# A change to a kernel

A Trainium2 kernel in raw Bass. Each change is traced through the code before it is run; then its result is given, and at the end why.

## The inputs

From the reference program:

~~~python
D_MODEL = 1024
BATCH = 1
SEQ = 1024
DEPTH = 1
DEC_BATCH = 1
DEC_SEQ = 256
PAST_LEN = 128
HEAD_DIM = 64
N_HEADS = 8
N_KV_HEADS = 2
GQ = N_HEADS // N_KV_HEADS
Q_DIM = N_HEADS * HEAD_DIM
KV_DIM = N_KV_HEADS * HEAD_DIM
WINDOW = 128
BLK = 128
N_BUCKETS = 32
MAX_DISTANCE = 128
D_INNER = 1024
SSD_HEAD_DIM = 64
N_SSD_HEADS = D_INNER // SSD_HEAD_DIM
N_SSD_GROUPS = 2
HPG = N_SSD_HEADS // N_SSD_GROUPS
D_STATE = 64
CHUNK = 128
CONV_WIDTH = 5
CONV_PAD = CONV_WIDTH // 2
BC_DIM = N_SSD_GROUPS * D_STATE
CONV_DIM = D_INNER + 2 * BC_DIM
N_EGROUPS = 4
EXPERTS_PER_GROUP = 4
N_EXPERTS = N_EGROUPS * EXPERTS_PER_GROUP
TOP_K_INNER = 2
D_EXPERT = 256
PLE_DIM = 256
EPS = 1e-6
SPLIT_SIZES = [Q_DIM, KV_DIM, KV_DIM, D_INNER, CONV_DIM, N_SSD_HEADS, N_SSD_HEADS, D_MODEL, D_MODEL]
IN_COLS = int(sum(SPLIT_SIZES))
SPLITS = [int(s) for s in np.cumsum(SPLIT_SIZES)[:-1]]
kernel_name = "hybrid_swa_ssd_hmoe_encoder"
~~~

The reference program's inputs, by name, type and shape:

~~~text
x_prompt: float32 [1, 1024, 1024]
x_sample: float32 [1, 256, 1024]
p_prompt: float32 [1, 1, 1024, 256]
p_sample: float32 [1, 1, 256, 256]
g_mix: float32 [1, 1024]
w_in: float32 [1, 1024, 5152]
rel_bias: float32 [32, 8]
attn_sink: float32 [1, 8]
w_attn_out: float32 [1, 512, 1024]
conv_w: float32 [1, 5, 1280]
conv_b: float32 [1, 1280]
a_log_f: float32 [1, 16]
a_log_b: float32 [1, 16]
dt_bias_f: float32 [1, 16]
dt_bias_b: float32 [1, 16]
d_skip: float32 [1, 16]
ssd_norm_g: float32 [1, 1024]
w_ssd_out: float32 [1, 1024, 1024]
w_out: float32 [1, 1024, 1024]
g_ffn: float32 [1, 1024]
router_g: float32 [1, 1024, 4]
router_g_b: float32 [1, 4]
router_e: float32 [1, 1024, 16]
router_e_b: float32 [1, 16]
w_gate_up: float32 [1, 16, 1024, 512]
w_down: float32 [1, 16, 256, 1024]
g_ple: float32 [1, 1024]
w_ple_gate: float32 [1, 1024, 1024]
w_ple_proj: float32 [1, 256, 1024]
g_final: float32 [1024]
~~~

## The kernel

This version passes the check below. Parts that the changes do not touch are left out, as marked.

~~~python
from contextlib import ExitStack
import numpy as np
import concourse.bass as bass
from concourse import mybir
F32 = mybir.dt.float32
F32R = mybir.dt.float32r
I32 = mybir.dt.int32
U32 = mybir.dt.uint32
ALU = mybir.AluOpType
ACT = mybir.ActivationFunctionType
AX = mybir.AxisListType
ds = bass.ds
P = 128
D = 1024
SEQS = (1024, 256)
T = sum(SEQS)
NT = T // P
# ... lines 18 to 25 left out
N_BUCKETS = 32
QB = SEQS[0] // P
N_SSD = 16
SSD_HEAD = 64
HPG = 8
# ... lines 31 to 34 left out
N_EXP = 16
F = 256
NB = (2 * T - N_EXP) // P + N_EXP
NBLK = NB + 1 - NB % 2
# ... lines 39 to 54 left out
def host_constants():
# ... lines 56 to 70 left out
    half, exact = N_BUCKETS // 2, N_BUCKETS // 4
# ... lines 72 to 84 left out
    def at(self, name, shape, dtype, offset):
        return self.nc.alloc_sbuf_tensor_at(name, shape, dtype, offset=offset)
    def sems(self, ctx, *names):
        made = [self.nc.alloc_semaphore(n) for n in names]
        self.used.extend(made)
        return made
# ... lines 91 to 95 left out
O_CONST = 16512
O_KEEP = O_CONST + 3872
O_W = O_KEEP + 4256
O_SSD = O_W + 9 * 4096
O_R1 = O_W + 12 * 4096
O_R2 = O_R1 + 20 * 4096
O_ST = O_R2 + 11 * 4096
O_X = O_ST + 20000
def weight_ring(k, tag):
    raw = k.at(f"wraw_{tag}", [P, 2, 1024], F32, O_W)
    hi = k.at(f"whi_{tag}", [P, 2, 1024], F32R, O_W + 2 * 4096)
    lo = k.at(f"wlo_{tag}", [P, 2, 1024], F32R, O_W + 4 * 4096)
    return raw, hi, lo
def split_pair(k, tag, ktiles=KT, offset=O_R1):
    hi = k.at(f"hi_{tag}", [P, ktiles, T], F32R, offset)
    lo = k.at(f"lo_{tag}", [P, ktiles, T], F32R, offset + ktiles * T * 4)
# ... lines 112 to 119 left out
class ResidentUnits:
    def __init__(self, k, tag, base, more, n_units=8, offset=O_W, slots=None, early=None):
        self.k, self.base, self.n, self.early = k, base, n_units, early
        at = slots or [offset + 4096 * j for j in range(12)] + list(more)
        self.raw = [k.at(f"{tag}_raw{n}", [P, 1024], F32, at[2 * n]) for n in range(n_units)]
        self.lo = [k.at(f"{tag}_lo{n}", [P, 1024], F32R, at[2 * n]) for n in range(n_units)]
        self.hi = [k.at(f"{tag}_hi{n}", [P, 1024], F32R, at[2 * n + 1]) for n in range(n_units)]
        self.w_in = k.sems(None, *(f"{tag}_w_in{n}" for n in range(n_units)))
# ... lines 128 to 139 left out
    def split_hi(self, act, n):
        act.wait_ge(self.w_in[n], 16)
        act.activation(self.hi[n][:, :], self.raw[n][:, :], ACT.Copy).then_inc(self.w_hi, 1)
    def split_lo(self, eng, n):
        eng.wait_ge(self.w_hi, n + 1)
        eng.tensor_tensor(self.lo[n][:, :], self.raw[n][:, :], self.hi[n][:, :].bitcast(F32), ALU.subtract
                          ).then_inc(self.low_part(n)[0], 1)
# ... lines 147 to 183 left out
def stage_project_conv(k, ctx, block, hi, lo, ring, project_z):
    nc, d = k.nc, k.d
    if True:
        raw, whi, wlo = ring
# ... lines 188 to 193 left out
        w_in = k.sems(ctx, "xbc_w_in0", "xbc_w_in1")
        w_hi, w_lo, mm_done, padded, conv_step, conv_read, silu_done, turned, tok_copied = k.sems(
# ... lines 196 to 244 left out
        def _(act):
            def split(c, s, n):
                act.wait_ge(w_in[s], 16 * n)
                act.wait_ge(mm_done, c + 1)
                act.activation(whi[:, s, :], raw[:, s, :], ACT.Copy).then_inc(w_hi, 1)
# ... lines 250 to 459 left out
        for bank, at, mask, rhs in ((0, 0, C_GT, f), (0, 160, C_LT, b), (1, 0, C_ONE, q.dta[:, :, :])):
# ... lines 461 to 483 left out
class States:
# ... lines 485 to 493 left out
        self.part = k.at("sst_part", [P, 512], F32, o_w + 8704)
# ... lines 495 to 526 left out
    def carry(self, dve, s):
# ... lines 528 to 530 left out
        for g in range(2):
            half, heads = slice(g * 512, (g + 1) * 512), slice(g * HPG, (g + 1) * HPG)
# ... lines 533 to 617 left out
def stage_project_rest(k, ctx, block, hi, lo, q, win, ring, xt_stored, ch_stored, early_copied, early_stored, first_lo, tok_copied):
    nc, d = k.nc, k.d
    n_tiles = 22 - EARLY
    if True:
        raw, whi, wlo = ring
# ... lines 623 to 629 left out
        w_in = k.sems(ctx, "rest_w_in0", "rest_w_in1")
        stored = k.sems(ctx, "rest_stored0", "rest_stored1")
        w_hi, w_lo, mm_done, copied = k.sems(ctx, "rest_w_hi", "rest_w_lo", "rest_mm", "rest_copied")
# ... lines 633 to 678 left out
        def _(act):
            act.sem_inc(copied, 2)
            act.preload_act_table_set("natural_log_exp_and_others")
            def split(c, s, n):
                act.wait_ge(w_in[s], 16 * n)
                act.wait_ge(mm_done, c + 1)
                act.activation(whi[:, s, :], raw[:, s, :], ACT.Copy).then_inc(w_hi, 1)
# ... lines 686 to 771 left out
def pe_token_tile(pe, out, hi, lo, t, w, c, ktiles=KT):
    for kk in range(ktiles):
        n, half = c * (ktiles // 2) + kk // 2, slice((kk % 2) * 512, (kk % 2) * 512 + 512)
# ... lines 775 to 780 left out
def stage_norm_project_z(k, ctx, block, hi, lo, load_next, split_next):
# ... lines 782 to 784 left out
    if True:
# ... lines 786 to 795 left out
        banks = ctx.enter_context(nc.psum_tensor("z_banks", [P, 3, 512], F32))
# ... lines 797 to 801 left out
        tile_done, silued, wd_in, wd_h, wd_l, dt_done, dt_copied, dt_turned, dt_kept, turned, hi_s, lo_s = k.sems(
# ... lines 803 to 840 left out
        def _(act):
# ... lines 842 to 848 left out
            def split(t):
                act.wait_ge(turned, t + 1)
                act.activation(of_tile(hi, t), tp, ACT.Copy).then_inc(hi_s, 1)
# ... lines 852 to 981 left out
def stage_attention(k, ctx, block, att_hi, att_lo, ring, win):
    nc, d = k.nc, k.d
    UNITS = 2 * NT
    if True:
# ... lines 986 to 1032 left out
        def _(pe):
# ... lines 1034 to 1044 left out
            def turn(u, i):
# ... lines 1046 to 1051 left out
                mm.then_inc(turned, 1)
# ... lines 1053 to 1093 left out
        def _(act):
# ... lines 1095 to 1100 left out
            def copy(u, i):
                j = 4 * u + i
                act.wait_ge(turned, j + 1)
                if j >= 4:
                    act.wait_ge(pv_done, j - 3)
                act.activation(pt[:, j % 4, :], tp[j % 2][:, 0:BAND], ACT.Copy).then_inc(pt_ready, 1)
            def split(n):
                act.wait_ge(att_turned, n + 1)
                act.activation(att_hi[:, :, n * P:(n + 1) * P], ap_[:, :, :], ACT.Copy).then_inc(att_hi_s, 1)
# ... lines 1110 to 1129 left out
        def _(dve):
            dve.tensor_scalar(nsink[:, :], sink[:, :], -1.0, None, ALU.mult).then_inc(sink_neg, 1)
            dve.wait_ge(sink_neg, 1)
            def stats(u):
                b, h = u % 3, u % 2
                dve.wait_ge(score_done, u + 1)
                if u >= 3:
                    dve.wait_ge(turned, 4 * (u - 2))
                dve.scalar_tensor_tensor(out=sc[:, b, :, :].rearrange("p (g m) n -> p g m n", g=N_KV),
                                         in0=sp_[:, :, 0:BAND].rearrange("p (g m) n -> p g m n", g=N_KV), scalar=HEAD ** -0.5,
                                         in1=k.bias[:, table(u // 2), :, :].rearrange("p (g h m) n -> p h g m n", g=N_KV, h=2)[:, h, :, :, :],
                                         op0=ALU.mult, op1=ALU.add).then_inc(scored, 1)
# ... lines 1142 to 1149 left out
                dve.tensor_tensor(pair(st[:, b, 2, :]), pair(st[:, b, 1, :]), of_unit(sink[:, :], h), ALU.add).then_inc(ready, 1)
            def scale(u):
# ... lines 1152 to 1154 left out
                dve.tensor_tensor(st[:, b, 5, :], pv[:, :, HEAD], st[:, b, 3, :], ALU.add).then_inc(pv_step, 1)
# ... lines 1156 to 1163 left out
            def rest(n):
                dve.wait_ge(att_hi_s, n + 1)
                dve.tensor_tensor(att_lo[:, :, n * P:(n + 1) * P], ap_[:, :, :], att_hi[:, :, n * P:(n + 1) * P].bitcast(F32),
                                  ALU.subtract).then_inc(att_lo_s, 1)
# ... lines 1168 to 1178 left out
def stage_out_att(k, ctx, block, hi, lo, ring, early, last_out, att_lo_s, att_turned, first_split):
    nc, d = k.nc, k.d
    UNITS = KT // 2
    raw, whi, wlo = ring
# ... lines 1183 to 1185 left out
    w_in = k.sems(ctx, "ao_w_in0", "ao_w_in1")
    g_in = k.sems(ctx, "ao_g_in0", "ao_g_in1")
    stored = k.sems(ctx, "ao_stored0", "ao_stored1")
    w_hi, w_lo, mm_done, sig, used = k.sems(ctx, *(f"ao_{n}" for n in ("w_hi", "w_lo", "mm", "sig", "used")))
    @block.sync
    def _(sp):
# ... lines 1192 to 1198 left out
        for c in range(KT):
            if c in (1, 3):
                u = 2 + c // 2
                sp.wait_ge(mm_done, c + 1)
                sp.dma_start(raw[:, u % 2, :], d["units"][U_AO + u]).then_inc(w_in[u % 2], 16)
# ... lines 1204 to 1210 left out
    def _(act):
        act.preload_act_table(ACT.Sigmoid)
        for c in range(KT):
            act.wait_ge(g_in[c % 2], 16 * (c // 2 + 1))
            act.activation(gate[c % 2][:, :], gate[c % 2][:, :], ACT.Sigmoid).then_inc(sig, 1)
            if c in (2, 4):
                u = c // 2 + 1
                act.wait_ge(w_in[u % 2], 16)
                act.activation(whi[:, u % 2, :], raw[:, u % 2, :], ACT.Copy).then_inc(w_hi, 1)
    @block.gpsimd
    def _(pool):
        for u in range(2, UNITS):
            pool.wait_ge(w_hi, u - 1)
            pool.tensor_tensor(wlo[:, u % 2, :], raw[:, u % 2, :], whi[:, u % 2, :].bitcast(F32), ALU.subtract).then_inc(w_lo, 1)
    @block.tensor
    def _(pe):
        def part(c, n):
# ... lines 1228 to 1241 left out
        for c in range(2):
            part(c, 2).then_inc(mm_done, 1)
        for c in range(2, KT):
            u = c // 2
            if u >= 2:
                pe.wait_ge(w_lo, u - 1)
# ... lines 1248 to 1263 left out
def stage_out_ssd(k, ctx, block, hi, lo, mixed, ring, y_lo_done, next_split, gain, out_w):
    nc, d = k.nc, k.d
    TOKENS = ((0, 512, 8), (512, 512, 16), (1024, 256, 20))
    if True:
        raw, whi, wlo = ring
# ... lines 1269 to 1272 left out
        w_in = k.sems(ctx, f"so_w_in0", f"so_w_in1")
        g_in = k.sems(ctx, f"so_g_in0", f"so_g_in1")
        w_scaled, w_hi, w_lo, mm_done, sig, used, prod_done, range_done, mixed_last = k.sems(
            ctx, *(f"so_{n}" for n in ("w_scaled", "w_hi", "w_lo", "mm", "sig", "used", "prod", "range", "mixed_last")))
        @block.sync
        def _(sp):
# ... lines 1279 to 1289 left out
            for u in range(2, KT):
                sp.wait_ge(mm_done, u - 1)
                sp.wait_ge(w_lo, max(u - 3, 0))
                sp.dma_start(raw[:, u % 2, :], d["units"][U_SO + u]).then_inc(w_in[u % 2], 16)
                load_gate(u)
            sp.wait_ge(w_lo, KT - 3)
            out_w.load_unit(sp, 2)
            sp.wait_ge(w_lo, KT - 2)
# ... lines 1298 to 1302 left out
        def _(act):
            act.preload_act_table(ACT.Sigmoid)
            for c in range(KT):
                act.wait_ge(g_in[c % 2], 32 * (c // 2 + 1))
                act.activation(gate[c % 2][:, :], gate[c % 2][:, :], ACT.Sigmoid).then_inc(sig, 1)
                if c + 2 < KT:
                    u = c + 2
                    act.wait_ge(w_in[u % 2], 16 * (u // 2))
                    for kk in range(KT):
                        part = raw[:, u % 2, kk * P:(kk + 1) * P]
                        act.activation(part, part, ACT.Copy, scale=gain[:, kk:kk + 1]).then_inc(w_scaled, 1)
                    act.wait_ge(mm_done, u - 1)
                    act.wait_ge(w_scaled, KT * (u - 1))
                    act.activation(whi[:, u % 2, :], raw[:, u % 2, :], ACT.Copy).then_inc(w_hi, 1)
# ... lines 1317 to 1322 left out
        def _(pool):
            for u in range(2, KT):
                pool.wait_ge(w_hi, u - 1)
                pool.tensor_tensor(wlo[:, u % 2, :], raw[:, u % 2, :], whi[:, u % 2, :].bitcast(F32), ALU.subtract).then_inc(w_lo, 1)
# ... lines 1327 to 1331 left out
        def _(pe):
            pe.wait_ge(next_split, 4)
            for u in range(KT):
                w, wl = (x[:, u % 2, :].rearrange("p (k c) -> p k c", k=KT) for x in (whi, wlo))
                if u >= 2:
                    pe.wait_ge(w_lo, u - 1)
# ... lines 1338 to 1353 left out
        def _(dve):
            for c in range(KT - 1):
# ... lines 1356 to 1364 left out
                dve.tensor_tensor(mixed[:, c, :], prod[s][:, :], other[s][:, :], ALU.add).then_inc(used, 1)
            dve.wait_ge(sig, KT)
            dve.wait_ge(used, KT - 2)
        def last_range(dve, n):
            c, size, _ = TOKENS[n]
            s, part = (KT - 1) % 2, slice(c, c + size)
            dve.wait_ge(range_done, n + 1)
            dve.tensor_tensor(prod[s][:, part], gp[s][:, n, 0:size], gate[s][:, part], ALU.mult).then_inc(prod_done, 1)
            dve.wait_ge(prod_done, 2 * (KT - 1) + n + 1)
            dve.tensor_tensor(mixed[:, KT - 1, part], prod[s][:, part], other[s][:, part], ALU.add).then_inc(mixed_last, 1)
    return used, range_done, mixed_last, last_range
def stage_ssd_scan(k, ctx, block, y_hi, y_lo, ring, out_att):
    nc, d = k.nc, k.d
    UNITS = 2 * NT
    if True:
# ... lines 1380 to 1417 left out
        def ways(t):
            return [n for n in range(2) if not (n == 0 and t in (0, QB)) and not (n == 1 and t in (QB - 1, NT - 1))]
        def part(t):
# ... lines 1421 to 1426 left out
        def params(sp):
            sp.dma_start(gain[:, :], d["norm_g"].rearrange("(c p) -> p c", p=P), allow_slow_non_contiguous=True).then_inc(par_in, 16)
            sp.dma_start(dsk[:, :], d["d_skip"].partition_broadcast(P)).then_inc(par_in, 16)
            sp.dma_start(bct[:, :, :, :].rearrange("p t q n -> p t (q n)"),
                         d["xtok"].rearrange("(t p) c -> p t c", p=P)[:, :, D:D + 2 * P]).then_inc(bct_in, 16)
        def load_chunk(sp, t):
# ... lines 1433 to 1448 left out
            for g in range(2):
# ... lines 1450 to 1454 left out
                if g == 0:
                    if t >= 2:
                        sp.wait_ge(m_used, 8 * t - 8)
                    sp.dma_start(xs[s][:, :], d["xtok"][t * P:(t + 1) * P, 0:D]).then_inc(x_in[s], 16)
                    sp.dma_start(hs[s][part(t), :], d["states"][t, part(t), :]).then_inc(x_in[s], 16)
# ... lines 1460 to 1471 left out
        after = k.const[:, C_GT:C_GT + P].bitcast(I32).unsqueeze(1).to_broadcast([P, 4, P])
# ... lines 1473 to 1484 left out
        def _(pool):
# ... lines 1486 to 1489 left out
            def same_token():
# ... lines 1491 to 1495 left out
                half = SSD_HEAD
                while half > 1:
# ... lines 1498 to 1500 left out
                    pool.wait_ge(same_step, 7 - half.bit_length() + 1)
# ... lines 1502 to 1590 left out
        def _(act):
# ... lines 1592 to 1613 left out
            def split(w):
                t, g = w // 2, w % 2
                act.wait_ge(normed, w + 1)
                act.activation(y_hi[:, 4 * g:4 * g + 4, t * P:(t + 1) * P], v[:, :, :], ACT.Copy).then_inc(hi_done, 1)
            def cb_copy(w):
# ... lines 1619 to 1621 left out
                act.activation(cb_s[w % 2][:, :], cm[:, 0:P], ACT.Copy).then_inc(cb_ready, 1)
# ... lines 1623 to 1637 left out
        def _(dve):
# ... lines 1639 to 1682 left out
            def rest(w):
# ... lines 1684 to 1689 left out
                dve.tensor_tensor(y_lo[:, 4 * g:4 * g + 4, here], v[:, :, :], y_hi[:, 4 * g:4 * g + 4, here].bitcast(F32),
                                  ALU.subtract).then_inc(lo_done, 1)
# ... lines 1692 to 1715 left out
class Routing:
    def __init__(self, k):
        o = O_KEEP + 3008
        self.logits = k.at("logits", [P, NT, 20], F32, o)
        self.weight = k.at("pair_weight", [P, 2, NT], F32, o + 800)
        self.slot = k.at("pair_slot", [P, 2, NT], I32, o + 896)
        self.ids = k.at("token_ids", [P, NT], I32, o + 1152)
        self.need = k.at("block_need", [P, NBLK], I32, O_KEEP)
# ... lines 1724 to 1729 stand in the diff
        self.raw = [k.at(f"ex_raw{s}", [P, 6, 1024], F32, O_W + 6 * 4096 * s) for s in range(2)]
        self.lo = k.at("ex_wlo", [P, 2, 6, 1024], F32R, O_W)
        self.hi = k.at("ex_whi", [P, 2, 6, 1024], F32R, O_W + 12 * 4096)
        self.w_in = [k.sems(None, *(f"ex_w_in{s}{n}" for n in range(6))) for s in range(2)]
# ... lines 1734 to 1739 stand in the diff
        self.xh = [k.at(f"ex_xh{s}", [P, KT, P], F32R, O_W + 4096 * at[0][s]) for s in range(2)]
        self.xl = [k.at(f"ex_xl{s}", [P, KT, P], F32R, O_W + 4096 * at[1][s]) for s in range(2)]
        self.xs = [k.at(f"ex_xs{s}", [P, KT, P], F32, O_W + 4096 * at[2][s]) for s in range(2)]
        self.x_turned, self.x_hi, self.x_lo, self.up_copied = k.sems(
# ... lines 1744 to 1750 left out
    def x_split(self, act, b, s):
        act.wait_ge(self.x_turned, b + 1)
        act.wait_ge(self.x_lo, b + 1)
        act.wait_ge(self.w_used[3], b + 1)
        act.activation(self.xh[s][:, :, :], self.tx[:, :, :], ACT.Copy)
        act.activation(self.xs[s][:, :, :], self.tx[:, :, :], ACT.Copy).then_inc(self.x_hi, 1)
# ... lines 1757 to 1760 left out
    def load(self, sp, e, n):
        at = (e * 6 + n) * P
        w = self.k.d["experts"][at:at + P, :] if e < N_EXP else self.k.d["units"][U_PG + n]
        sp.dma_start(self.raw[e % 2][:, n, :], w).then_inc(self.w_in[e % 2][n], 16)
    def split_hi(self, eng, e, n):
        eng.wait_ge(self.w_in[e % 2][n], 16 * (e // 2 + 1))
        if eng is self.k.nc.scalar:
            eng.activation(self.hi[:, e % 2, n, :], self.raw[e % 2][:, n, :], ACT.Copy).then_inc(self.w_hi[n], 1)
        else:
            eng.tensor_copy(self.hi[:, e % 2, n, :], self.raw[e % 2][:, n, :]).then_inc(self.w_hi[n], 1)
    def split_lo(self, eng, e, n):
        eng.wait_ge(self.w_hi[n], e + 1)
        eng.tensor_tensor(self.lo[:, e % 2, n, :], self.raw[e % 2][:, n, :], self.hi[:, e % 2, n, :].bitcast(F32),
                          ALU.subtract).then_inc(self.w_lo[n], 1)
# ... lines 1775 to 1778 left out
def out_units(k):
    st = [O_ST + 5120 * j for j in range(4)]
    raw = [O_W + 9 * 4096, O_W + 11 * 4096, O_W, O_W + 4096, st[0], st[2], st[1], st[3]]
    hi = [O_W + 10 * 4096, O_ST + 5 * 4096] + [O_W + j * 4096 for j in (2, 4, 3, 5, 6, 7)]
    return ResidentUnits(k, "out", U_OUT, [], slots=[x for pair in zip(raw, hi) for x in pair], early=4)
def stage_out_route(k, ctx, block, mixed, hi, lo, x1, r, w, y_lo_done, gated, range_done, mixed_last, last_range):
    nc, d = k.nc, k.d
    if True:
# ... lines 1787 to 1790 left out
        part = k.at("nr_part", [P, 2, P], F32, O_ST + 6 * 4096 + 1408)
# ... lines 1792 to 1798 left out
        tile_done, added, m_hi, m_lo, par_in, stored, turned, copied, routed = k.sems(
# ... lines 1800 to 1834 left out
        def _(act):
            def part_copy(t):
# ... lines 1837 to 1839 left out
                act.activation(part[:, t % 2, :], pp[:, :], ACT.Copy).then_inc(part_copied, 1)
            for t in range(NT):
                act.wait_ge(mixed_last, ranges(t))
                act.activation(of_tile(hi, t), of_tile(mixed, t), ACT.Copy).then_inc(m_hi, 1)
# ... lines 1844 to 1847 left out
            for t in range(NT + 1):
# ... lines 1849 to 1853 left out
                if t:
                    act.wait_ge(turned, t)
                    act.activation(of_tile(turned_h2, t - 1), tp[:, :, :], ACT.Copy).then_inc(copied, 1)
            part_copy(NT - 1)
        @block.tensor
        def _(pe):
            def turn(t):
# ... lines 1861 to 1865 left out
                mm.then_inc(turned, 1)
# ... lines 1867 to 1875 left out
            def logits(t):
                pe.wait_ge(part_copied, t + 1)
                pe.matmul(lp[:, t, :], part[:, t % 2, :], pick[:, :], start=True, stop=True).then_inc(routed, 1)
# ... lines 1879 to 1904 left out
        def _(dve):
# ... lines 1906 to 1913 left out
            for q in range(1, 4):
                a = ident[:, 0:20] if q == 1 else pick[:, :]
                dve.tensor_tensor(pick[:, :], a, ident[:, 32 * q:32 * q + 20], ALU.add).then_inc(picked, 1)
                dve.wait_ge(picked, q)
            dve.wait_ge(m_lo, NT)
            for t in range(NT):
                dve.wait_ge(x_in, 16 * (t + 1))
                dve.wait_ge(tile_done, t + 1)
                dve.tensor_tensor(x1[:, t, :], zp[t % 2][:, :], xin[:, :], ALU.add).then_inc(added, 1)
# ... lines 1923 to 1927 left out
def stage_route(k, ctx, block, r, ew):
    nc, d = k.nc, k.d
    if True:
        at = [O_R2 + NT * 4096]
# ... lines 1932 to 1944 left out
        nb, upto, first, ones = (tile(n, [P, N_EXP]) for n in ("nb", "upto", "first", "ones"))
# ... lines 1946 to 1964 left out
        out = [k.at(f"pp_out{s}", [P, D], F32, O_W + (22 + s) * 4096) for s in range(2)]
        ew.tx = ctx.enter_context(nc.psum_tensor("ex_tx", [P, KT, P], F32))
        tp = [ew.tx[:, 4 * s:4 * s + 4, :].rearrange("p (c t) n -> p c t n", c=kt) for s in range(2)]
        zp = [ctx.enter_context(nc.psum_tensor(f"pp_p{s}", [P, D], F32)) for s in range(2)]
        pp_stored = k.sems(ctx, "pp_stored0", "pp_stored1")
        p_in0, p_in1, p_turned, hi_s, lo_s, pp_done, pp_copied = k.sems(
            ctx, *(f"pp_{n}" for n in ("p_in0", "p_in1", "turned", "hi", "lo", "done", "copied")))
# ... lines 1972 to 1976 left out
        def _(sp):
            p = d["p"].rearrange("(t p) c -> p t c", p=P)
            sp.dma_start(w.raw[0][:, :], d["units"][U_PP]).then_inc(w.w_in[0], 16)
            sp.dma_start(pin[:, 0:4, :], p[:, 0:4, :]).then_inc(p_in0, 16)
            sp.dma_start(w.raw[1][:, :], d["units"][U_PP + 1]).then_inc(w.w_in[1], 16)
# ... lines 1982 to 1987 stand in the diff
                if t < 6:
                    ew.load(sp, 1, t)
        @block.vector
        def _(dve):
# ... lines 1992 to 2009 left out
            dve.tensor_tensor(gexp[:, :, :], lg, over4(gmax[:, :]), ALU.subtract).then_inc(exp_in, 1)
            step(dve.tensor_tensor(wide[:, :, :, :], le, goh[:, :, :].unsqueeze(3).to_broadcast([P, NT, 4, 4]), ALU.mult))
            step(dve.tensor_reduce(sel[:, :, :], wide[:, :, :, :].rearrange("p t g e -> p t e g"), AX.X, ALU.add))
# ... lines 2013 to 2016 left out
            dve.tensor_tensor(e2[:, :], m2[:, :], m1[:, :], ALU.subtract).then_inc(exp_in, 1)
# ... lines 2018 to 2021 left out
            dve.tensor_tensor(both[:, :, :], a1[:, :, :], a2[:, :, :], ALU.add).then_inc(pair_done, 1)
# ... lines 2023 to 2030 left out
            def p_rest(m):
                dve.wait_ge(hi_s, m + 1)
                dve.tensor_tensor(two_tiles(p_lo, m), tp[m % 2], two_tiles(p_hi, m).bitcast(F32), ALU.subtract
                                  ).then_inc(lo_s, 1)
# ... lines 2035 to 2051 left out
            step(dve.scalar_tensor_tensor(out=off[:, :, :], in0=first[:, :].unsqueeze(1).to_broadcast([P, NT, N_EXP]),
                                          scalar=float(P), in1=off[:, :, :], op0=ALU.mult, op1=ALU.add))
            p_rest(2)
            for n, a in enumerate((a1, a2)):
                step(dve.tensor_tensor(w16[:, :, :], a[:, :, :], off[:, :, :], ALU.mult))
                step(dve.tensor_reduce(slot[:, n, :], w16[:, :, :], AX.X, ALU.add))
# ... lines 2058 to 2060 left out
            step(dve.tensor_scalar(block_of[:, :, :], r.slot[:, :, :], 7, None, ALU.logical_shift_right))
# ... lines 2062 to 2072 left out
            step(dve.tensor_tensor(past[:, :, :], upto[:, :].unsqueeze(1).to_broadcast([P, NBLK, N_EXP]),
                                   k.const[:, C_IOTA:C_IOTA + NBLK].unsqueeze(2).to_broadcast([P, NBLK, N_EXP]), ALU.is_le))
            step(dve.tensor_reduce(bex[:, :], past[:, :, :], AX.X, ALU.add))
            step(dve.tensor_scalar(r.need[:, :], bex[:, :], float(N_EXP - 1), 1.0, ALU.min, ALU.add))
            step(dve.tensor_scalar(r.ring[:, :], r.need[:, :], 1, 1, ALU.bitwise_and, ALU.bitwise_xor))
# ... lines 2078 to 2083 stand in the diff
        def _(act):
            act.preload_act_table(ACT.Exp)
            act.wait_ge(exp_in, 1)
            act.activation(gexp[:, :, :], gexp[:, :, :], ACT.Exp).then_inc(exps, 1)
# ... lines 2088 to 2090 left out
            act.sem_inc(ew.x_hi, 1)
            act.sem_inc(ew.up_copied, 2)
            w.split_hi(act, 0)
            def p_split(m):
                act.wait_ge(p_turned, m + 1)
                act.activation(two_tiles(p_hi, m), tp[m % 2], ACT.Copy).then_inc(hi_s, 1)
            def copy(t):
# ... lines 2098 to 2100 left out
                act.activation(out[t % 2][:, :], zp[t % 2][:, :], ACT.Copy).then_inc(pp_copied, 1)
            w.split_hi(act, 1)
# ... lines 2103 to 2113 left out
        def _(pe):
            def turn(m):
                if m >= 2:
                    pe.wait_ge(lo_s, m - 1)
# ... lines 2118 to 2121 left out
            def product(t):
                pe.wait_ge(lo_s, t // 2 + 1)
# ... lines 2124 to 2149 left out
            for n in range(6):
                pe.sem_inc(ew.w_used[n], 2)
            for t in range(5, NT):
                if t == NT - 2:
                    pe.wait_ge(lo_s, NT // 2)
# ... lines 2155 to 2164 left out
def stage_experts(k, ctx, block, r, ew, gu, banks, token_set, pp_done, pp_stored):
    nc, d = k.nc, k.d
    if True:
        raw, whi, wlo = ew.raw, ew.hi, ew.lo
# ... lines 2169 to 2180 left out
        w_lo, w_used = ew.w_lo, ew.w_used
# ... lines 2182 to 2193 left out
        def _(sp):
            sp.wait_ge(token_set, 1)
            for e in range(2, N_EXP + 1):
                past = sp.value_load(r.past[0:1, e - 2:e - 1], min_val=2, max_val=NBLK + 2)
                for n in range(6):
                    sp.wait_ge(w_used[n], past)
                    ew.load(sp, e, n)
        @block.vector
        def _(dve):
            dve.wait_ge(pp_done, NT)
            for e in range(1, N_EXP + 1):
                for n in range(6):
# ... lines 2206 to 2210 left out
                    dve.wait_ge(w_lo[n], e + 1)
        @block.gpsimd
        def _(pool):
# ... lines 2214 to 2217 left out
            def x_rest(b, s):
                pool.wait_ge(x_hi, b + 2)
                pool.tensor_tensor(xl[s][:, :, :], xs[s][:, :, :], xh[s][:, :, :].bitcast(F32), ALU.subtract).then_inc(x_lo, 1)
# ... lines 2221 to 2223 left out
            def a_rest(b, s):
                pool.wait_ge(a_hi, b + 2)
                pool.tensor_tensor(al[s][:, :, :], asr[s][:, :, :], ah[s][:, :, :].bitcast(F32), ALU.subtract).then_inc(a_lo, 1)
            pool.sem_inc(x_lo, 2)
# ... lines 2228 to 2240 left out
        def _(pe):
# ... lines 2242 to 2246 left out
            def gate_up(b, s):
# ... lines 2248 to 2250 left out
                for n in range(4):
                    pe.wait_ge(w_lo[n], need)
# ... lines 2253 to 2258 left out
                    mm.then_inc(w_used[n], 1)
            def down(b, s):
# ... lines 2261 to 2263 left out
                for n in range(2):
                    pe.wait_ge(w_lo[4 + n], need)
# ... lines 2266 to 2271 left out
                    mm.then_inc(w_used[4 + n], 1)
# ... lines 2273 to 2294 left out
        def _(act):
            act.sem_inc(a_hi, 1)
            act.sem_inc(y_copied, 1)
            for s in range(2):
                act.sem_inc(stored[s], 16)
            def gate(b, s):
                act.wait_ge(w_used[3], b + 3)
                act.activation(act_t[s][:, :], gu[s][:, 0:F], ACT.Silu)
                act.activation(up[s][:, :], gu[s][:, F:2 * F], ACT.Copy).then_inc(up_copied, 1)
            def y_copy(b, s):
                act.wait_ge(w_used[5], b + 3)
                act.wait_ge(stored[s], 8 * (b - s) + 16)
                act.activation(ys[s][:, :], yp[:, :], ACT.Copy).then_inc(y_copied, 1)
            def a_split(b, s):
                act.wait_ge(a_turned, b + 1)
                act.activation(ah[s][:, :, :], ta[:, :, :], ACT.Copy)
                act.activation(asr[s][:, :, :], ta[:, :, :], ACT.Copy).then_inc(a_hi, 1)
            def store(b, s):
                act.wait_ge(y_copied, b + 2)
                act.dma_start(d["y_slots"][ds(b * P, P), :], ys[s][:, :]).then_inc(stored[s], 16)
            def body(b, s, more):
                if more:
                    ew.x_split(act, b + 1, 1 - s)
                gate(b, s)
                if more < NBLK - 1:
                    y_copy(b - 1, 1 - s)
                a_split(b, s)
                if more < NBLK - 1:
# ... lines 2323 to 2328 stand in the diff
    def __init__(self, k, ew):
        self.k = k
        self.lo = [ew.lo[:, 0, n, :] for n in range(6)] + [k.at(f"pg_lo{n}", [P, 1024], F32R, O_W + n * 4096) for n in (6, 7)]
        self.hi = [ew.hi[:, 0, n, :] for n in range(6)] + [k.at(f"pg_hi{n}", [P, 1024], F32R, O_W + (n + 2) * 4096) for n in (6, 7)]
        self.raw = {n: k.at(f"pg_raw{n}", [P, 1024], F32, O_W + n * 4096) for n in (6, 7)}
        self.w_in = k.sems(None, "pg_w_in6", "pg_w_in7")
        self.w_hi, self.w_lo = k.sems(None, "pg_w_hi", "pg_w_lo")
# ... lines 2336 to 2347 stand in the diff
def stage_output(k, ctx, block, r, x, ew, banks, rt_p, y_stored):
    nc, d = k.nc, k.d
    if True:
        at = [O_W + (18 + t) * 4096 for t in range(14)] + [O_W + n * 4096 for n in (10, 11)] + [O_ST + n * 4096 for n in range(4)]
        hi, lo = ([k.at(f"g_{n}{t}", [P, KT, P], F32R, at[h * NT + t]) for t in range(NT)] for h, n in enumerate(("hi", "lo")))
        first, second = ([k.at(f"g_{n}{t}", [P, D], F32, at[h * NT + t]) for t in range(NT)]
                         for h, n in enumerate(("first", "second")))
        w = GateUnits(k, ew)
        xn = [k.at(f"cm_xn{s}", [P, D], F32, O_ST + 4096 * (4 + s)) for s in range(2)]
        norm = TileNorm(k, "cn", d["g_ple"], O_CONST + 512, O_KEEP + 1024)
        final = TileNorm(k, "fn", d["g_final"], O_R2 + 10 * 4096, O_KEEP + 1248)
        tp = [ew.tx, banks[0][:, :].rearrange("p (c n) -> p c n", c=KT)]
# ... lines 2360 to 2366 stand in the diff
        def _(sp):
            def store(t):
                out = d["y_prompt"][0, t * P:(t + 1) * P, :] if t < QB else d["y_sample"][0, (t - QB) * P:(t - QB + 1) * P, :]
                sp.wait_ge(final.normed, t + 1)
                sp.dma_start(out, first[t][:, :]).then_inc(stored, 16)
            for n in range(4):
                sp.wait_ge(ew.w_used[n], NBLK + 2)
            w.load(sp)
            for n in (4, 5):
                sp.wait_ge(ew.w_used[n], NBLK + 2)
# ... lines 2377 to 2382 stand in the diff
                if t >= 2:
                    sp.wait_ge(p_in[t % 2], 16 * (t // 2))
                if t < NT - 1:
                    sp.dma_start(second[t][:, :], d["pp"][t * P:(t + 1) * P, :]).then_inc(p_in[t % 2], 16)
                if t:
                    store(t - 1)
                if t == 2:
                    sp.wait_ge(gated, 1)
                    sp.dma_start(second[0][:, :], d["pp"][(NT - 1) * P:NT * P, :]).then_inc(p_in[2], 16)
# ... lines 2392 to 2394 left out
        def _(pool):
            def gather(t):
                if t >= 2:
                    pool.wait_ge(combined, t - 1)
                for n, view in enumerate((first, second)):
                    pool.indirect_dma_start(out=view[t][:, :], out_offset=None, in_=d["y_slots"],
                                            in_offset=bass.IndirectOffsetOnAxis(ap=r.slot[:, n, t:t + 1].bitcast(U32), axis=0)
# ... lines 2402 to 2415 stand in the diff
                    norm.root(pool, t + 2)
                if t:
                    final.root(pool, t - 1)
        @block.scalar
        def _(act):
            act.preload_act_table(ACT.Sigmoid)
            def square(t):
                act.wait_ge(combined, t + 1)
                if t >= 2:
                    act.wait_ge(turned, t - 1)
                norm.square(act, t, x[:, t, :], xn[t % 2][:, :])
# ... lines 2427 to 2434 stand in the diff
            for t in range(NT + 1):
                if t + 1 < NT:
                    split(t + 1)
                if t:
                    act.wait_ge(tile_done, t)
                    act.activation(first[t - 1][:, :], zp[(t - 1) % 2][:, :], ACT.Sigmoid).then_inc(sig, 1)
                if t + 2 < NT:
                    square(t + 2)
                if t:
                    act.wait_ge(added, t)
                    final.square(act, t - 1, x[:, t - 1, :], first[t - 1][:, :])
        @block.tensor
        def _(pe):
            def turn(t):
                pe.wait_ge(norm.normed, t + 1)
                if t >= 2:
                    pe.wait_ge(lo_s, t - 1)
                for c in range(KT):
                    mm = pe.transpose(tp[t % 2][:, c, :], xn[t % 2][:, c * P:(c + 1) * P], ident)
                mm.then_inc(turned, 1)
# ... lines 2455 to 2457 left out
            for t in range(NT):
                if t + 1 < NT:
                    turn(t + 1)
                pe.wait_ge(lo_s, t + 1)
                if t >= 2:
                    pe.wait_ge(sig, t - 1)
                for c in range(2):
                    mm = pe_token_tile(pe, zp[t % 2][:, c * 512:(c + 1) * 512], hi[t][:, :, :], lo[t][:, :, :], t, w, c)
# ... lines 2466 to 2473 stand in the diff
                    xt = x[:, t, :]
                    dve.scalar_tensor_tensor(out=xt, in0=view[t][:, :], scalar=r.weight[:, n, t:t + 1], in1=xt,
                                             op0=ALU.mult, op1=ALU.add).then_inc(combined if n else part, 1)
            def rest(t):
                dve.wait_ge(hi_s, t + 1)
                dve.tensor_tensor(lo[t][:, :, :], tp[t % 2][:, :, :], hi[t][:, :, :].bitcast(F32), ALU.subtract
                                  ).then_inc(lo_s, 1)
            def add_pp(t):
                last = t == NT - 1
                dve.wait_ge(p_in[2 if last else t % 2], 16 if last else 16 * (t // 2 + 1))
                dve.wait_ge(sig, t + 1)
                dve.tensor_tensor(first[t][:, :], first[t][:, :], second[0 if last else t][:, :], ALU.mult).then_inc(gated, 1)
# ... lines 2486 to 2497 stand in the diff
            for t in range(NT + 1):
                if t + 1 < NT:
                    rest(t + 1)
                if t + 2 < NT:
                    combine(t + 2)
# ... lines 2503 to 2507 left out
                if t:
                    final.scale(dve, t - 1)
                    final.apply(dve, t - 1, x[:, t - 1, :], first[t - 1][:, :])
def build(nc, dram, upto=99):
    scratch = {
        "bc": ([2 * P, T], F32), "xtok": ([T, D + 256], F32), "rest": ([22 * P, T], F32),
        "zch": ([NT, P, D], F32), "frow": ([NT, 2, N_SSD, P], F32), "lrow": ([NT, 2, N_SSD, P], F32),
        "erow": ([NT, 2, N_SSD, P], F32), "states": ([NT, P, D], F32), "mix_a": ([D, T], F32), "bias_line": ([N_HEADS, 512], F32),
        "h2": ([T, D], F32), "y_slots": ([NBLK * P, D], F32),
        "pp": ([T, D], F32),
# ... lines 2518 to 2523 left out
    hi, lo = split_pair(k, "h")
# ... lines 2525 to 2538 left out
    mixed = k.at("mixed", [P, KT, T], F32, O_R2)
    so_ring = weight_ring(k, "so")
    with k.nc.Block() as block:
# ... lines 2542 to 2546 left out
                    return stage_out_att(k, inner, block, att_hi, att_lo, ring, early, *done)
            done = stage_ssd_scan(k, ctx, block, y_hi, y_lo, so_ring, out_att)
        out_w = out_units(k)
# ... lines 2550 to 2556 stand in the diff
    k.clear_semaphores()
    ew = ExpertWeights(k, r)
    with ExitStack() as ctx:
        with k.nc.Block() as block:
            gu, banks, token_set, pp_done, pp_stored, rt_p = stage_route(k, ctx, block, r, ew)
            y_stored = stage_experts(k, ctx, block, r, ew, gu, banks, token_set, pp_done, pp_stored)
            stage_output(k, ctx, block, r, x1, ew, banks, rt_p, y_stored)
def _units(w_in, w_attn_out, w_ssd_out, w_out, w_ple_gate, w_ple_proj):
# ... lines 2565 to 2570 left out
    q, kk, v, z, xbc, dt, ga, gs = np.split(w_in, np.cumsum([512, 128, 128, 1024, 1280, 32, 1024]), axis=1)
    q = q.reshape(D, N_KV, GQ, HEAD).transpose(0, 2, 1, 3).reshape(D, N_HEADS * HEAD)
# ... lines 2573 to 2607 left out
~~~

## The check

Each version is built for the chip and then run in the instruction-level simulator with its race detector on. The run must end, and the outputs must be finite and agree with the reference within bounds. A version can fail by a data race, a semaphore race, a deadlock, NaN or inf, wrong values, a read of memory that it has not written, or a refusal by the build. The simulator fills memory that was never written with NaN and refuses most reads of bytes that still belong to an earlier tile. The race detector takes semaphore waits and drains, with what follows from them, as order. Queue order serves between TensorE's matmuls and transposes, except in the row-tile case below; on another engine it does not order a compute instruction's write after an earlier compute instruction's read, whatever the distance. It also counts as data races, when nothing orders them, two engines on one PSUM bank and 32-partition quadrant, reads included; two matmuls from different row tiles of one tiling mode into one bank and quadrant; and two Pool instructions in which different Q7 cores both read or both write the same 16 partitions, the cores being counted from each operand's start partition. A wait on an engine's compute instruction covers its earlier compute instructions. Most reads of SBUF or PSUM bytes last written under another tensor's name are refused, padding included.

## Change 1, to the kernel above

~~~diff
--- before.py
+++ after.py
@@ -1724,6 +1724,9 @@
         self.ring = k.at("block_ring", [P, NBLK], I32, O_KEEP + 160)
         self.past = k.at("blocks_past", [P, N_EXP], I32, O_KEEP + 320)
         self.token = k.at("slot_token", [P, NBLK], I32, O_KEEP + 384)
+        self.n_used = k.at("blocks_used", [P, 1], I32, O_KEEP + 768)
+        self.half = k.at("blocks_half", [P, 1], I32, O_KEEP + 800)
+        self.stores = k.at("stores_used", [P, 2], I32, O_KEEP + 832)
 class ExpertWeights:
     def __init__(self, k, r):
         self.k, self.r = k, r
@@ -1734,6 +1737,7 @@
         self.w_hi = k.sems(None, *(f"ex_w_hi{n}" for n in range(6)))
         self.w_lo = k.sems(None, *(f"ex_w_lo{n}" for n in range(6)))
         self.w_used = k.sems(None, *(f"ex_w_used{n}" for n in range(6)))
+        self.used_step, self.last_filled = k.sems(None, "blocks_used_step", "last_block_filled")
         self.x = [k.at(f"ex_x{s}", [P, D], F32, o) for s, o in enumerate((O_X, O_X + 4096, O_W + 27 * 4096, O_W + 28 * 4096))]
         self.x_in = k.sems(None, *(f"ex_x_in{s}" for s in range(4)))
         at = ((24, 29), (25, 30), (26, 31))
@@ -1982,6 +1986,7 @@
             sp.dma_start(pin[:, 4:NT, :], p[:, 4:NT, :]).then_inc(p_in1, 16)
             for n in range(6):
                 ew.load(sp, 0, n)
+            sp.dma_start(d["y_slots"][(NBLK - 1) * P:NBLK * P, :], k.x1[:, 0, :]).then_inc(ew.last_filled, 16)
             for t in range(NT):
                 sp.wait_ge(pp_copied, t + 1)
                 sp.dma_start(d["pp"][t * P:(t + 1) * P, :], out[t % 2][:, :]).then_inc(pp_stored[t % 2], 16)
@@ -2078,6 +2083,14 @@
             step(dve.tensor_scalar(r.past[:, :], upto[:, :], 2.0, None, ALU.add))
             dve.wait_ge(found, 1)
             dve.tensor_copy(r.token[:, :], pp[0][:, 160:160 + NBLK]).then_inc(token_set, 1)
+            dve.tensor_copy(r.n_used[:, :], upto[:, N_EXP - 1:N_EXP]).then_inc(ew.used_step, 1)
+            dve.wait_ge(ew.used_step, 1)
+            dve.tensor_scalar(r.half[:, :], r.n_used[:, :], 1, None, ALU.logical_shift_right).then_inc(ew.used_step, 1)
+            dve.wait_ge(ew.used_step, 2)
+            dve.tensor_scalar(r.stores[:, 1:2], r.half[:, :], 16.0, 16.0, ALU.mult, ALU.add)
+            dve.tensor_tensor(r.half[:, :], r.n_used[:, :], r.half[:, :], ALU.subtract).then_inc(ew.used_step, 1)
+            dve.wait_ge(ew.used_step, 3)
+            dve.tensor_scalar(r.stores[:, 0:1], r.half[:, :], 16.0, 16.0, ALU.mult, ALU.add).then_inc(ew.used_step, 1)
             for n in range(6):
                 ew.split_lo(dve, 0, n)
         @block.scalar
@@ -2323,6 +2336,7 @@
                     store(b - 1, 1 - s)
             blocks(act, body)
             y_copy(NBLK - 1, 0)
+            act.wait_ge(ew.last_filled, 16)
             store(NBLK - 1, 0)
     return stored
 class GateUnits:
@@ -2336,12 +2350,11 @@
     def load(self, sp):
         for n in (6, 7):
             sp.dma_start(self.raw[n][:, :], self.k.d["units"][U_PG + n]).then_inc(self.w_in[n - 6], 16)
-    def split_hi(self, act, n):
-        act.wait_ge(self.w_in[n - 6], 16)
-        act.activation(self.hi[n][:, :], self.raw[n][:, :], ACT.Copy).then_inc(self.w_hi, 1)
-    def split_lo(self, eng, n):
-        eng.wait_ge(self.w_hi, n - 5)
-        eng.tensor_tensor(self.lo[n][:, :], self.raw[n][:, :], self.hi[n][:, :].bitcast(F32), ALU.subtract).then_inc(self.w_lo, 1)
+    def split(self, dve, n):
+        dve.wait_ge(self.w_in[n - 6], 16)
+        dve.tensor_copy(self.hi[n][:, :], self.raw[n][:, :]).then_inc(self.w_hi, 1)
+        dve.wait_ge(self.w_hi, n - 5)
+        dve.tensor_tensor(self.lo[n][:, :], self.raw[n][:, :], self.hi[n][:, :].bitcast(F32), ALU.subtract).then_inc(self.w_lo, 1)
     def wait_unit(self, pe, n):
         if n >= 6:
             pe.wait_ge(self.w_lo, n - 5)
@@ -2360,7 +2373,8 @@
         zp = [banks[1], rt_p[:, :, :].rearrange("p a n -> p (a n)")]
         y_in = [k.sems(ctx, f"cm_in{n}0", f"cm_in{n}1") for n in range(2)]
         p_in = k.sems(ctx, "pg_p_in0", "pg_p_in1", "pg_p_in_last")
-        combined, part, turned, hi_s, lo_s = k.sems(ctx, *(f"cm_{n}" for n in ("combined", "part", "turned", "hi", "lo")))
+        combined, part, turned, hi_s, lo_s, used_stored = k.sems(ctx, *(f"cm_{n}" for n in (
+            "combined", "part", "turned", "hi", "lo", "used_stored")))
         tile_done, sig, gated, added, stored = k.sems(ctx, "pg_tile", "pg_sig", "pg_gated", "pg_added", "pg_stored")
         ident = k.const[:, C_ID:C_ID + P]
         @block.sync
@@ -2377,6 +2391,7 @@
             norm.load(sp)
             for n in range(2):
                 sp.wait_ge(y_in[n][0], 16)
+            sp.wait_ge(y_stored[0], 8 * (NBLK + 1) + 16)
             final.load(sp)
             for t in range(NT):
                 sp.wait_ge(tile_done, t + 1)
@@ -2402,14 +2417,23 @@
                                             ).then_inc(y_in[n][t % 2], 16)
             for n in (norm, final):
                 n.ready(pool)
-            pool.wait_ge(y_stored[0], 8 * (NBLK + 1) + 16)
-            pool.wait_ge(y_stored[1], 8 * (NBLK - 1) + 16)
+            pool.wait_ge(ew.used_step, 4)
+            pool.wait_ge(ew.last_filled, 16)
+            counts = [pool.value_load(r.stores[0:1, s:s + 1], min_val=16, max_val=8 * (NBLK + 1) + 16) for s in range(2)]
+            for s in range(2):
+                pool.wait_ge(y_stored[s], counts[s])
+                pool.sem_inc(used_stored, 1)
+            pool.wait_ge(used_stored, 2)
+            pool.wait_ge(ew.w_used[3], NBLK + 2)
             gather(0)
             gather(1)
             norm.root(pool, 0)
             gather(2)
             norm.root(pool, 1)
             for t in range(NT + 1):
+                if t == 1:
+                    pool.wait_ge(y_stored[0], 8 * (NBLK + 1) + 16)
+                    pool.wait_ge(y_stored[1], 8 * (NBLK - 1) + 16)
                 if t + 3 < NT:
                     gather(t + 3)
                 if t + 2 < NT:
@@ -2427,8 +2451,6 @@
             def split(t):
                 act.wait_ge(turned, t + 1)
                 act.activation(hi[t][:, :, :], tp[t % 2][:, :, :], ACT.Copy).then_inc(hi_s, 1)
-            for n in (6, 7):
-                w.split_hi(act, n)
             square(0)
             square(1)
             split(0)
@@ -2466,8 +2488,9 @@
                 mm.then_inc(tile_done, 1)
         @block.vector
         def _(dve):
-            def combine(t):
-                for n, view in enumerate((first, second)):
+            def combine(t, ways=(0, 1)):
+                for n in ways:
+                    view = (first, second)[n]
                     dve.wait_ge(y_in[n][t % 2], 16 * (t // 2 + 1))
                     if n:
                         dve.wait_ge(part, t + 1)
@@ -2486,12 +2509,13 @@
                 dve.wait_ge(gated, t + 1)
                 xt = x[:, t, :]
                 dve.tensor_tensor(xt, xt, first[t][:, :], ALU.add).then_inc(added, 1)
-            w.split_lo(dve, 6)
-            w.split_lo(dve, 7)
+            w.split(dve, 6)
+            w.split(dve, 7)
             combine(0)
+            combine(1, (0,))
             norm.scale(dve, 0)
-            combine(1)
             norm.apply(dve, 0, x[:, 0, :], xn[0][:, :])
+            combine(1, (1,))
             norm.scale(dve, 1)
             norm.apply(dve, 1, x[:, 1, :], xn[1][:, :])
             rest(0)
@@ -2550,7 +2574,7 @@
         with ExitStack() as ctx:
             last = stage_out_ssd(k, ctx, block, y_hi, y_lo, mixed, so_ring, *done, out_w)
         m_hi, m_lo = split_pair(k, "m")
-        x1 = k.at("x1", [P, NT, D], F32, O_R2)
+        x1 = k.x1 = k.at("x1", [P, NT, D], F32, O_R2)
         r = Routing(k)
         with ExitStack() as ctx:
             stage_out_route(k, ctx, block, mixed, m_hi, m_lo, x1, r, out_w, done[0], *last)
~~~

### Trace

1. Hunks in order.
- Routing gains `n_used`, `half`, `stores`, I32, at `O_KEEP + 768`, `+ 800`, `+ 832`.
- ExpertWeights gains semaphores `used_step` and `last_filled`.
- SP in stage_route copies `k.x1[:, 0, :]` to the last 128 rows of `y_slots`, raising `last_filled`.
- DVE in stage_route computes store counts into `r.stores`, through `r.n_used` and `r.half`.
- ACT waits on `last_filled` before `store(NBLK - 1, 0)`.
- GateUnits: `split_hi` and `split_lo` become one DVE `split`; ACT's two calls go.
- stage_output gains `used_stored`; SP waits on all even stores before `final.load`.
- Pool waits for the counted stores and `w_used[3]`, and moves the full waits to `t == 1`.
- DVE's `combine` takes `ways`, and the first combines are reordered.
- `k.x1` is set in build.

2. New SBUF places. Printed neighbours: need 0..140, ring 160..300, past 320..384, token 384..524. The new ones are 768..772, 800..804 and 832..840; TileNorm starts at 1024. No printed overlap; users of 524..1024 in left-out lines cannot be checked.

3. Count arithmetic. `r.past` is `upto + 2`, compared with `w_used`, which starts at 2 and gains 1 per block, so `upto[:, 15]` is the number of used blocks, n. NB = 2544 // 128 + 16 = 35, so NBLK = 35. For n = 35: half = 17, `stores[1]` = 17*16+16 = 288, then 35-17 = 18 and `stores[0]` = 304. The `max_val` is 8*36+16 = 304. Even blocks below n number ceil(n/2), odd ones floor(n/2). The formula is right, and the initial 16 comes from `act.sem_inc(stored[s], 16)`.

4. Can `y_stored` reach a count with an earlier store unfinished? `y_copy(b, s)` waits `stored[s] >= 8 * (b - s) + 16`, which for b = 4 is 48: the initial 16 and both earlier even stores. One DMA per semaphore is in flight, so each multiple of 16 names one completed store.

5. The DVE sequence, instruction by instruction:
- (a) `tensor_copy(r.n_used, upto[...])`, used_step to 1; `wait_ge(used_step, 1)`.
- (b) `tensor_scalar(r.half, r.n_used, 1, ..., logical_shift_right)`, to 2; `wait_ge(used_step, 2)`.
- (c) `dve.tensor_scalar(r.stores[:, 1:2], r.half[:, :], 16.0, 16.0, ALU.mult, ALU.add)`, with no increment.
- (d) `dve.tensor_tensor(r.half[:, :], r.n_used[:, :], r.half[:, :], ALU.subtract)`, to 3.
- (e) after `wait_ge(used_step, 3)`, `stores[:, 0:1]`, to 4.

The reads after writes are covered: (b) by value 1, (c) and (d) by value 2, (e) by value 3. Is the write in (d) ordered after the read in (c)? Both touch the 4 bytes per partition at `O_KEEP + 800`. Between (c) and (d) stands no wait and no drain, and (c) raises no semaphore. The last wait before (d) is for value 2, which covers (b) only. Value 3 is raised by (d) itself, so it comes too late. The check states that queue order outside TensorE does not order a write after an earlier read. The Vector page of the Trainium skill says the per-instruction DRAIN is a start-to-start gap and not a data-visibility fence, so it supplies no semaphore order. (c) reading and (d) writing `r.half` stay unordered: a data race. (d) reading and writing its own operand is one instruction and is no matter.

6. Is (c)'s result itself safe for Pool? Pool waits for used_step 4, raised by (e); a wait on an engine's compute instruction covers its earlier compute instructions. `stores` is complete there.

7. The fill of the last block. SP reads `x1[:, 0, :]`, written in the earlier Block. The later writer is `combine(0)`, which follows `y_in[0][0]`, raised by a gather issued after Pool's `wait_ge(ew.last_filled, 16)`. ACT also waits before storing block 34. These bytes are ordered.

8. Early gather destinations. Gathers 0 to 3 precede the full wait: first at O_W units 18..21, second at 28..31. Units 18..21 are `ew.hi[:, 1, 0..3]`. `w_used[3] >= 37` follows the last gate_up, 2 + 35. Units 28 to 31 are `x[3]`, `xh[1]`, `xl[1]`, `xs[1]`; assuming the left-out slot choice is parity and modulo 4, block 34 uses slot 0 and `x[2]`, so they are free. Gather 4 goes to units 22 and 10, which the last `down` reads; it follows the full wait at t = 1.

9. Early gather source. `in_=d["y_slots"]` names the whole tensor while stores of blocks n..34 may be in flight. By real rows, slots lie in blocks below n, already stored. Whether the detector takes the rows or the whole tensor is not printed; if the whole, this is another unordered DRAM pair.

10. GateUnits on DVE. `tensor_copy` F32 to F32R is the form that `split_hi` already has for a non-ACT engine. The lo write aliases raw, after `wait_ge(self.w_hi, n - 5)`, so the copy's read is done. w_in comes from SP after `w_used` 0..3, and the waits lead back only to earlier DVE instructions: no cycle.

11. Reordered combine. `combine(1, (0,))` raises part to 2; way 1 waits `part, 2`. Pool issues gathers 0 and 1 without needing DVE's combines, and `gather(2)` needs `combined >= 1`, from `combine(0)`. No deadlock.

12. Weighing. The unordered pair in step 5 is met on every schedule, in stage_route, well before the output stage. Step 9 is only possible, and would be of the same kind. Nothing printed shows a refusal by the build or a hang. The forecast is a data race reported on `blocks_half` between the two adjacent DVE instructions.

Verdict before the run: it fails with a data race (chance of passing: 6 in 100).

### Result

The version passed the check. It also gave the right result on a Trainium2 chip.

## Why change 1 passed

A near version failed with a data race:

~~~text
RaceCondition: Single-core race (core 0)
WRITE(cn_g_14126) without proper synchronization with prior op READ(stores_used_9769) which is Pool_sequencer instruction #386, but this WRITE is only synchronized with Pool_sequencer instructions through #381. The current op is SDMA packets on HWDGE queue of SP (qSPDynamicHW) engines 0,1,2,3,4,5,6,7,8,9,10,11,12,13,14,15 (#531 on engine 0).
Prior Instruction I-14204 :  PL TensorLoad wait:S[blocks_used_step]>=4 out=[R[Pool_tmp_load_stores_used_9769_14203]] in=[dt.int32@stores_used_9769_set:[[2, 1], [1, 1]]] 
[cut]
~~~

From that version to this one (the hunks that bear on the fault; 8 others are left out):

~~~diff
--- before.py
+++ after.py
@@ -1725,8 +1725,7 @@
         self.past = k.at("blocks_past", [P, N_EXP], I32, O_KEEP + 320)
         self.token = k.at("slot_token", [P, NBLK], I32, O_KEEP + 384)
-        self.n_used = k.at("blocks_used", [P, 1], I32, O_KEEP + 544)
-        self.half = k.at("blocks_half", [P, 1], I32, O_KEEP + 576)
-        self.stores = k.at("stores_used", [P, 2], I32, O_KEEP + 608)
-        self.used_step, = k.sems(None, "blocks_used_step")
+        self.n_used = k.at("blocks_used", [P, 1], I32, O_KEEP + 768)
+        self.half = k.at("blocks_half", [P, 1], I32, O_KEEP + 800)
+        self.stores = k.at("stores_used", [P, 2], I32, O_KEEP + 832)
 class ExpertWeights:
     def __init__(self, k, r):
~~~

The easiest place to break is the site of the three new counters in reused memory. `TileNorm(k, "cn", d["g_ple"], O_CONST + 512, O_KEEP + 1024)` puts its gain at `O_CONST + 512`. If the gain is D = 1024 float32, 4096 bytes, which the left-out `TileNorm` body would confirm, it ends at `O_CONST + 4608`. Since `O_KEEP` is `O_CONST + 3872`, that end is `O_KEEP + 736`.

The near version's `stores_used` at `O_KEEP + 608` lies inside. SP's `norm.load(sp)` waits on `w_used`, which says nothing of Pool's later `value_load`. The message names exactly this pair: SP's DMA WRITE of `cn_g` against Pool's TensorLoad READ of `stores_used`, with Pool ordered only through #381 and the load at #386. The load waits for `blocks_used_step` 4, so it is the first of the two.

This version's `O_KEEP + 768`, `+ 800` and `+ 832` lie above 736 and below 1024, so load and DMA touch different bytes. The deciding rule, from the message, is that a write by another queue to bytes that were read before needs synchronization with that read.

Older residents below 736, such as `token` (384 to 524), also lie under the gain; their printed accesses are DVE's in stage_route and, in the expert stage, only SP's own `value_load` of `r.past`, and `norm.load` follows `w_used` reaching `NBLK + 2`.

The trace in hindsight. Step 5 made the verdict. `r.half` read in (c) and overwritten in (d) was called a race, but the run reported none. Why the detector accepts it, against its stated rule on writes after reads, is not shown.

For the chip, the step borrowed the Vector page's visibility warning, which concerns a read after a write. On a write after a read that page has no such warning: it says the next op waits until the pipe empties, but adds that an op that is not held starts earlier. The PSUM page calls the queue strict FIFO.

Step 2 missed the real risk. "TileNorm starts at 1024" took the second offset and overlooked the first, `O_CONST + 512`. With `O_KEEP = O_CONST + 3872` and a 1024-wide gain, the reach to `O_KEEP + 736` follows. The new 768 was thus safe by 32 bytes, a margin the step never computed.

Step 9's possible race on `y_slots` was not reported either in the passing run.

To carry over. When small buffers are added at fixed offsets in reused SBUF, compute the full byte reach of every later tensor placed from a neighbouring base, and ask which wait orders its DMA after the last read of the new bytes.
